# A change to a kernel

A Trainium2 kernel in raw Bass. Each change is traced through the code before it is run; then its result is given, and at the end why.

## The inputs

From the reference program:

~~~python
D_MODEL = 1024
BATCH = 1
SEQ = 512
DEPTH = 1
CONV_WIDTH = 512
CONV_KERNEL = 31
N_HEADS = 8
QK_NOPE_DIM = 64
QK_ROPE_DIM = 32
V_HEAD_DIM = 64
Q_LORA_RANK = 384
KV_LORA_RANK = 256
ROPE_THETA = 10000.0
Q_BLOCK = 128
QK_HEAD_DIM = QK_NOPE_DIM + QK_ROPE_DIM
MLA_WIDTH = N_HEADS * V_HEAD_DIM
D_FF = 2816
FFN_KERNEL = 3
N_BRANCHES = 2
NORM_EPS = 1e-6
IN_SPLITS = (2 * CONV_WIDTH, Q_LORA_RANK, KV_LORA_RANK, QK_ROPE_DIM, N_BRANCHES * D_MODEL)
D_IN = 2 * CONV_WIDTH + Q_LORA_RANK + KV_LORA_RANK + QK_ROPE_DIM + N_BRANCHES * D_MODEL
ATT_HEADS = 8
ATT_HEAD_DIM = 128
KV_LATENT = 256
IDX_HEADS = 8
IDX_DIM = 64
TOPK_MAX = 256
ATT_SCALE = ATT_HEAD_DIM ** -0.5
INDEX_SCALE = (IDX_HEADS ** -0.5) * (IDX_DIM ** -0.5)
DN_HEADS = 8
DN_DK = 128
DN_DV = 128
CONV_WIDTH_2 = 4
CHUNK = 64
N_GROUPS = 4
EXPERTS_PER_GROUP = 8
N_EXPERTS = N_GROUPS * EXPERTS_PER_GROUP
EXPERT_TOPK = 2
EXPERT_FF = 512
MOE_BLOCK = 128
LN_EPS = 1e-5
RMS_EPS = 1e-6
N_IN = sum(COL_SIZES)
def setup_inputs(seed=0):
    out = dict(first_inputs(seed))
    for name, value in second_inputs(seed + 1).items():
        if name != "x":
            out[name + "_2"] = value
    return out
def setup_inputs(seed=0):
    import zlib
    import numpy as np
    out = dict(_drawn_inputs(seed))
    spreads = {}
    factors = {'norm1_g': 4.662,
     'conv_dw_b': 3.056,
     'conv_ln_g': 4.217,
     'conv_ln_b': 4.872,
     'b_conv_out': 3.364,
     'q_norm_g': 8.0,
     'kv_norm_g': 8.0,
     'norm2_g': 3.224,
     'ffn_dw_b': 3.06,
     'b_ada_2': 3.941,
     'kv_norm_g_2': 8.0,
     'dn_norm_g_2': 26.552}
    for name, (base, spread) in spreads.items():
        noise = np.random.default_rng([zlib.crc32(name.encode()), seed]).standard_normal(out[name].shape)
        drawn = base * np.exp(spread * noise) if base else spread * noise
        out[name] = jnp.asarray(drawn.astype(out[name].dtype))
    for name, factor in factors.items():
        out[name] = (out[name] * factor).astype(out[name].dtype)
    return out
~~~

## The kernel

This version passes the check below. Parts that the changes do not touch are left out, as marked.

~~~python
from contextlib import ExitStack
import numpy as np
import concourse.bass as bass
from concourse import mybir
ACT = mybir.ActivationFunctionType
ALU = mybir.AluOpType
AX = mybir.AxisListType
F32 = mybir.dt.float32
I32 = mybir.dt.int32
BF16 = mybir.dt.bfloat16
U32 = mybir.dt.uint32
P = 128
S = 512
TT = S // P
D = 1024
DT = D // P
# ... lines 17 to 21 left out
FF = 2816
FT = FF // P
RING = 4
CHUNK = 16
PART = 32
BANKS = 8
SUM_SLOTS = 7
HALF_S = S // 2
# ... lines 30 to 36 stand in the diff
    def __init__(self):
        self.blocks = []
        self.jobs = []
        self.number = {}
        self.banks = {}
        self.held = {}
        self.holder = [None] * BANKS
        self.claimed = [0] * BANKS
        self.claims = 0
        self.pair_at = []
        self.pair_of = {}
        self.rotation(range(BANKS))
        self.emptied = {}
        self.count = {"act": 0, "dve": 0}
        self.first = {}
        self.last_user = {}
    def weights(self, blocks):
        at = len(self.blocks)
        self.blocks += blocks
        return at
    def align(self, n):
        while len(self.blocks) % CHUNK + n > CHUNK:
            self.blocks.append(None)
# ... lines 60 to 62 left out
    def claim(self, name, i, bank):
        self.banks[name, i] = bank
        self.held[name, i] = self.holder[bank]
        self.holder[bank] = (name, i)
        self.claims += 1
        self.claimed[bank] = self.claims
    def pair(self, first, second, blocks, between=lambda: None):
        self.align(CHUNK)
        at = self.weights(blocks[0] + blocks[1])
        bank = self.twins[0]
        self.twins = self.twins[1:] + [bank]
        for j, (name, i, engine) in enumerate((first, second)):
            self.pair_of[name, i] = len(self.pair_at)
            self.job(name, i, engine, shared=(at, CHUNK), bank=bank + j)
# ... lines 77 to 82 stand in the diff
            self.plain = self.plain[1:] + [bank]
        self.claim(name, i, bank)
        n = len(self.jobs)
        self.jobs.append((name, i, engine))
        self.number[name, i] = n
        self.count[engine] += 1
        self.emptied[name, i] = (engine, self.count[engine])
        if blocks is not None:
            at, many = self.weights(blocks), len(blocks)
        elif shared is not None:
            at, many = shared
        else:
            return
        self.first[name, i] = at
        for c in range(at // CHUNK, (at + many - 1) // CHUNK + 1):
            self.last_user[c] = n
def column_blocks(weight, rows, cols):
    return [(weight, k, cols) for k in range(rows // P)]
def span(a, n=P):
    return ("cols", a, n)
def make_plan():
# ... lines 104 to 106 left out
    while len(p.blocks) % CHUNK:
        p.blocks.append(None)
    return p
def plan_first(p):
# ... lines 111 to 143 left out
    for t in range(DT):
        p.pair(("g1", t, "act"), ("g2", t, "act"), [column_blocks("w_in", D, span(at + t * P)) for at in (g0, g0 + D)])
    p.rotation(range(BANKS))
    for t in range(DT):
        p.job("mo", t, "dve", column_blocks("w_mla_out", H1 * VD, span(t * P)))
# ... lines 149 to 152 left out
    for t in range(DT):
        p.job("co", t, "dve", column_blocks("w_conv_out", CW, span(t * P)))
    p.rotation((6, 7), (0, 2, 4))
    for t in range(0, DT, 2):
        p.pair(("wo", t, "dve"), ("wo", t + 1, "dve"), [column_blocks("w_out", D, span(i * P)) for i in (t, t + 1)])
    p.rotation(range(BANKS))
    p.job("ss2", 0, "act")
    p.job("fg", 0, "dve", column_blocks("w_ffn_up", D, span(0)))
    p.job("fu", 0, "dve", column_blocks("w_ffn_up", D, span(FF)))
    p.rotation((6, 7), (0, 2, 4))
# ... lines 163 to 171 stand in the diff
    if block is None:
        return out
    name, k, cols = block
    w = inputs[name]
    w = w.reshape(-1, w.shape[-1])[k * P:(k + 1) * P]
    kind = cols[0]
    if kind == "cols":
        c = w[:, cols[1]:cols[1] + cols[2]]
        out[:, :c.shape[1]] = c
    elif kind == "rope":
# ... lines 182 to 187 left out
    elif kind == "pair":
        out[:, :64] = w[:, cols[1]:cols[1] + 64]
        out[:, 64:] = w[:, cols[2]:cols[2] + 64]
    elif kind == "head":
        out[:, :w.shape[1]] = w
    elif kind == "small":
        for j, at in enumerate((C_WI, C_A, C_B)):
            out[:, 8 * j:8 * j + 8] = w[:, at:at + 8]
    elif kind == "v":
# ... lines 197 to 200 left out
def experts_array(inputs):
    gate, up = inputs["w_gate_2"][0], inputs["w_up_2"][0]
    half = EF // 2
    both = np.concatenate([gate[:, :, :half], up[:, :, :half], gate[:, :, half:], up[:, :, half:]], axis=2)
    out = np.zeros((NE, 3, P, PART * P), np.float32)
    for i, (w, tiles) in enumerate(((both[:, :D // 2], 4), (both[:, D // 2:], 4), (inputs["w_down_2"][0], 4))):
        out[:, i] = w.reshape(NE, tiles, P, -1).transpose(0, 2, 1, 3).reshape(NE, P, -1)
    return out
def stream_array(inputs, plan):
    n = len(plan.blocks) // CHUNK
    out = np.zeros((n, P, CHUNK, P), np.float32)
    for i, b in enumerate(plan.blocks):
# ... lines 213 to 218 stand in the diff
def vec_layout():
    at = 0
    for name, n in (("norm1_g", 8), ("conv_dw_w", CT * CK), ("conv_dw_b", CT), ("conv_ln_g", CT),
                    ("conv_ln_b", CT), ("b_conv_out", 8), ("q_norm_g", 3), ("kv_norm_g", 2),
                    ("norm2_g", 8), ("ffn_dw_w", 2 * FT * 3), ("ffn_dw_b", 2 * FT),
                    ("norm_f_g", 8), ("freq", 1), ("phase", 1), ("turn", 1),
                    ("b_ada_2", 48), ("kv_norm_g_2", 2), ("conv_w_2", 24 * 4),
# ... lines 226 to 230 left out
def vec_array(inputs):
    out = np.zeros((P, NVEC), np.float32)
# ... lines 233 to 235 left out
    def flat(name):
        return inputs[name].reshape(inputs[name].shape[-1])
    for name, n in (("norm1_g", 8), ("conv_dw_b", CT), ("conv_ln_g", CT), ("conv_ln_b", CT),
                    ("b_conv_out", 8), ("q_norm_g", 3), ("kv_norm_g", 2), ("norm2_g", 8),
                    ("ffn_dw_b", 2 * FT), ("norm_f_g", 8), ("b_ada_2", 48), ("kv_norm_g_2", 2),
                    ("dn_norm_g_2", 1)):
        put(name, columns(flat(name), n))
    put("conv_dw_w", inputs["conv_dw_w"][0].reshape(CK, CT, P).transpose(2, 1, 0).reshape(P, -1))
    put("ffn_dw_w", inputs["ffn_dw_w"][0].reshape(3, 2 * FT, P).transpose(2, 1, 0).reshape(P, -1))
    put("conv_w_2", inputs["conv_w_2"][0].reshape(4, 24, P).transpose(2, 1, 0).reshape(P, -1))
    put("ln_g_2", columns(inputs["ln_g_2"][0, 0], 8))
# ... lines 247 to 255 left out
class Core:
    def __init__(self, nc, ctx, plan, args):
        self.nc, self.ctx, self.plan, self.args = nc, ctx, plan, args
        self.sems = {}
        self.given = {"act": 0, "dve": 0}
        self.ps = ctx.enter_context(nc.psum_tensor("banks", [P, BANKS, 512], F32))
        self.ring = self.sb("ring", [P, 4 * PART * P])
        self.ident = self.sb("ident", [P, P])
        self.ones = self.sb("ones", [P, P])
        self.vecs = self.sb("vecs", [P, NVEC])
        self.cons = self.sb("cons", [P, 4 + DT])
        self.arena = self.sb("arena", [P, ARENA])
        self.small = self.sb("small", [P, SMALL])
        self.mod = self.sb("modulation", [P, MOD_TILES])
        self.route_w = self.sb("route_weights", [P, DT, NG + NE])
        self.route = self.view(RT_, ROUTE)
        rows = nc.dram_tensor("expert_rows", [NB * SLOTS, D], F32, kind="Internal").ap()
        results = nc.dram_tensor("expert_results", [NB * SLOTS, D], F32, kind="Internal").ap()
        self.x_spill = nc.dram_tensor("first_result", [P, TT, D], F32, kind="Internal").ap()
        self.mod_rows = nc.dram_tensor("modulation_rows", [6, D], F32, kind="Internal").ap()
        self.y_spill = nc.dram_tensor("attention_result", [P, DT, S], F32, kind="Internal").ap()
        self.xs_rows, self.y_rows = rows, results
        self.xs_blocks = rows.rearrange("(b p) n -> b p n", p=SLOTS)
        self.y_blocks = results.rearrange("(b p) n -> b p n", p=SLOTS)
    def sb(self, name, shape, dt=F32):
        return self.ctx.enter_context(self.nc.sbuf_tensor(name, shape, dt))
    def sem(self, name):
        if name not in self.sems:
            self.sems[name] = self.ctx.enter_context(self.nc.semaphore(name))
        return self.sems[name]
# ... lines 286 to 288 left out
    def view(self, at, *shape):
        n = int(np.prod(shape))
        assert at + n <= ARENA, (at, n)
        v = self.arena[:, at:at + n]
        if len(shape) == 2:
            return v.rearrange("p (a b) -> p a b", a=shape[0])
        if len(shape) == 3:
            return v.rearrange("p (a b c) -> p a b c", a=shape[0], b=shape[1])
        return v
    def bank(self, name, i):
        return self.ps[:, self.plan.banks[name, i], :]
    def reused(self, name, i):
        return self.plan.held[name, i] is not None
    def bank_free(self, name, i):
        return self.put_away(*self.plan.held[name, i])
    def finished(self, name, i):
        return self.sem("job_done"), self.plan.number[name, i] + 1
    def put_away(self, name, i):
        who, value = self.plan.emptied[name, i]
# ... lines 308 to 314 stand in the diff
    def summed(self, n, j):
        o = 2 * PART * P + (3 * n + j) % SUM_SLOTS * 512
        return self.ring[:, o:o + 512]
    def aside(self, n):
        o = 2 * PART * P + SUM_SLOTS * 512 + n % 2 * HALF_S
        return self.ring[:, o:o + HALF_S]
    def mixed(self, at=None):
        v = self.ring[:, 3 * PART * P:4 * PART * P] if at is None else self.arena[:, at:at + PART * P]
        return v.rearrange("p (j k s) -> p j k s", j=4, k=4)
    def emptied(self, who, name, i):
        self.given[who] += 1
        assert self.plan.emptied[name, i] == (who, self.given[who]), (name, i, who)
        return self.sem("emptied_" + who)
ARENA = 34936 + 64
X_, H_, BIG_ = 0, 4096, 8192
U_ = BIG_ + FT * S
CV_ = U_ + CT * (S + CK - 1)
C_ = CV_ + CT * S
SQ_ = C_ + 3072
RS_ = SQ_ + 4 * S
TAB_ = RS_ + S
TMP_ = TAB_ + S
O_ = TMP_ + 6 * S
SM_ = O_ + 2048
HG_ = BIG_
HR_ = U_
# ... lines 341 to 352 stand in the diff
    s1, s2, s4 = (c.summed(n, j) for j in range(3))
    v.wait_ge(*c.landed(at))
    if n >= 2:
        v.wait_ge(c.sem("pair_second"), n - 1)
    v.tensor_tensor(s1, w21, w22, ALU.add)
    v.drain()
    v.tensor_tensor(s2, s1, w11, ALU.subtract)
    v.tensor_tensor(w21, w11, w21, ALU.subtract)
    v.drain()
    v.tensor_tensor(s4, w12, s2, ALU.subtract).then_inc(c.sem("weight_sums"), 1)
def moving_sums(c, v, rows, mixed):
    b11, b12, b21, b22 = (rows[:, 4 * k:4 * k + 4, s * HALF_S:(s + 1) * HALF_S] for k in range(2) for s in range(2))
    t1, t2, t3, t4 = (mixed[:, j] for j in range(4))
    v.tensor_tensor(t1, b12, b11, ALU.subtract).then_inc(c.sem("moving_sums"), 1)
    v.tensor_tensor(t3, b22, b12, ALU.subtract).then_inc(c.sem("moving_sums"), 1)
    v.drain()
    v.tensor_tensor(t2, b22, t1, ALU.subtract).then_inc(c.sem("moving_sums"), 1)
    v.drain()
    v.tensor_tensor(t4, b21, t2, ALU.subtract).then_inc(c.sem("moving_sums"), 1)
class Halves:
    def __init__(self, c, first, second, rows, mixed, sums):
        self.c, self.first, self.second = c, first, second
        self.n = c.plan.pair_of[first]
        self.at = c.plan.pair_at[self.n]
        self.rows, self.mixed, self.sums = rows, mixed, sums
        a, b = c.bank(*first), c.bank(*second)
        self.c11, self.c12 = a[:, 0:HALF_S], a[:, HALF_S:S]
        self.c21, self.c22 = b[:, 0:HALF_S], b[:, HALF_S:S]
def pair_product(pe, out, weights, moving, first=False):
    for k in range(4):
        m = pe.matmul(out, weights[:, k * P:(k + 1) * P], moving[:, k, :], start=first and k == 0, stop=k == 3,
                      skip_group_check=True)
    return m
def pair_opens(c, pe, h, fresh):
    for name, i in (h.first, h.second):
        if c.reused(name, i):
            pe.wait_ge(*c.bank_free(name, i))
    if fresh:
        half = c.ones[:, :].bitcast(BF16)
# ... lines 392 to 395 left out
    pe.wait_ge(c.sem("moving_sums"), h.sums + 1)
    pair_product(pe, h.c12, c.summed(h.n, 0), h.mixed[:, 0]).then_inc(c.sem("pair_opened"), 1)
def pair_second(c, pe, h):
    pe.wait_ge(c.sem("pair_seeded"), h.n + 1)
    pe.wait_ge(c.sem("moving_sums"), h.sums + 3)
    pair_product(pe, h.c22, c.summed(h.n, 1), h.mixed[:, 1])
    pair_product(pe, h.c11, c.weight(h.at + 4, 4), h.rows[:, 4:8, 0:HALF_S]).then_inc(c.sem("pair_second"), 1)
def pair_third(c, pe, h):
    pe.wait_ge(c.sem("pair_upper"), h.n + 1)
    pair_product(pe, h.c22, c.weight(h.at + 8, 4), h.mixed[:, 2]).then_inc(c.sem("pair_third"), 1)
    pair_product(pe, h.c12, c.summed(h.n, 2), h.rows[:, 4:8, HALF_S:S]).then_inc(c.sem("job_done"), 1)
def pair_closes(c, pe, h):
    pe.wait_ge(c.sem("pair_lower"), h.n + 1)
    pe.wait_ge(c.sem("moving_sums"), h.sums + 4)
    pair_product(pe, h.c21, c.weight(h.at + 12, 4), h.mixed[:, 3]).then_inc(c.sem("job_done"), 1)
# ... lines 411 to 428 left out
def pair_seeds(c, a, h):
    a.wait_ge(c.sem("pair_opened"), h.n + 1)
    a.activation(h.c22, h.c11, ACT.Copy)
    a.activation(c.aside(h.n), h.c12, ACT.Copy).then_inc(c.sem("pair_seeded"), 1)
def pair_upper(c, v, h):
    v.wait_ge(c.sem("pair_second"), h.n + 1)
    v.tensor_tensor(h.c12, h.c22, c.aside(h.n), ALU.add).then_inc(c.sem("pair_upper"), 1)
def pair_lower(c, v, h):
    v.wait_ge(c.sem("pair_third"), h.n + 1)
    v.tensor_copy(h.c21, h.c22)
    v.tensor_tensor(h.c22, h.c22, c.aside(h.n), ALU.add).then_inc(c.sem("pair_lower"), 1)
def first_pe(c, pe):
# ... lines 441 to 448 left out
    squares = [0, 0]
    def gemm(name, i, rhs, tiles, ready=None, since=0):
        if c.reused(name, i):
            pe.wait_ge(*c.bank_free(name, i))
        bank, at = c.bank(name, i), c.plan.first[name, i]
        for k in range(tiles):
            if k == 0 or (at + k) % CHUNK == 0:
                pe.wait_ge(*c.landed(at + k))
            if ready:
                pe.wait_ge(c.sem(ready), since + k + 1)
            m = pe.matmul(bank, c.weight(at + k), rhs(k), start=k == 0, stop=k == tiles - 1)
        m.then_inc(c.sem("job_done"), 1)
    def column_sum(name, k, tiles):
        if k == 0 and c.reused(name, 0):
            pe.wait_ge(*c.bank_free(name, 0))
        squares[0] += 1
        pe.wait_ge(c.sem("squares"), squares[0])
        m = pe.matmul(c.bank(name, 0), c.ones[:, :], sq[:, k % 4, :], start=k == 0, stop=k == tiles - 1)
        m.then_inc(c.sem("job_done") if k == tiles - 1 else sq_used, 1)
# ... lines 468 to 490 left out
    for t in range(TT):
        pe.wait_ge(*c.bank_free("v", t))
        bank = c.bank("v", t)
        pe.wait_ge(*c.landed(c.plan.first["v", t]))
# ... lines 495 to 497 left out
        m.then_inc(c.sem("job_done"), 1)
# ... lines 499 to 501 left out
    for i in range(n + 2):
        if i < n:
            hd, t = i // TT, i % TT
            pe.wait_ge(*c.bank_free("sc", i))
# ... lines 506 to 508 left out
            pe.matmul(bank, qT[0:96, hd, t * P:(t + 1) * P], kT[0:96, hd, :], start=True, stop=True) \
                .then_inc(c.sem("job_done"), 1)
        if 1 <= i <= n:
            pe.wait_ge(*c.bank_free("pt", i - 1))
# ... lines 513 to 516 left out
            m.then_inc(c.sem("job_done"), 1)
        if i >= 2:
            j = i - 2
            hd = j // TT
            pe.wait_ge(*c.bank_free("pv", j))
# ... lines 522 to 526 left out
            m.then_inc(c.sem("job_done"), 1)
    for t in range(TT):
        pe.wait_ge(*c.bank_free("ot", t))
        bank = c.bank("ot", t)
# ... lines 531 to 533 left out
        m.then_inc(c.sem("job_done"), 1)
    pairs_pe(c, pe, gate_pairs(c))
    pe.wait_ge(*c.put_away("ot", TT - 1))
    for t in range(DT):
        gemm("mo", t, lambda k: oT[:, k, :], TT)
        if t == MEAN_AT:
            pe.wait_ge(*c.bank_free("cmean", 0))
# ... lines 541 to 544 left out
            m.then_inc(c.sem("job_done"), 1)
        if t == VAR_AT:
            column_sums("cvar", CT)
    for t in range(DT):
        gemm("co", t, lambda k: cv[:, k, :], CT, ready=None if t else "cn")
    def wo_squares(j):
        for t in (2 * j - 2, 2 * j - 1):
            if t >= 0:
                column_sum("ss2", t, DT)
    pe.wait_ge(*c.put_away("co", TT - 1))
    pairs_pe(c, pe, out_pairs(c), 0, wo_squares)
    for k in (DT - 2, DT - 1):
        column_sum("ss2", k, DT)
# ... lines 558 to 567 stand in the diff
    x, h = c.view(X_, DT, S), c.view(H_, DT, S)
    qc, kvc, kr = c.view(C_, 3, S), c.view(C_ + 3 * S, 2, S), c.view(C_ + 5 * S, S)
    qT, kT, v = c.view(BIG_, H1, S), c.view(BIG_ + 4096, H1, S), c.view(BIG_ + 8192, TT, S)
    sq, tmp, rstd = c.view(SQ_, 4, S), c.view(TMP_, 6, S), c.view(RS_, S)
    prob, probT = c.view(TMP_, 2, S), c.view(TMP_ + 2 * S, 2, S)
    o, oT, cv = c.view(O_, TT, S), c.view(C_, TT, S), c.view(CV_, CT, S)
    nmax, rsum = c.view(SM_, 4), c.view(SM_ + 4, 4)
    eps = c.cons[:, 0:1]
    used = [0]
    def squares(source, tiles, before=lambda k: None, tables=False):
        for k in range(tiles):
            if tables and k == tiles - 1:
                a.activation(nmax[:, 3:4], eps, ACT.Sqrt)
            before(k)
            if k >= 4:
                used[0] += 1
                a.wait_ge(c.sem("squares_used"), used[0])
            a.activation(sq[:, k % 4, :], source(k), ACT.Square).then_inc(c.sem("squares"), 1)
        used[0] += tiles - 1 - max(tiles - 4, 0)
    def root(name, width, out=None):
        a.wait_ge(*c.finished(name, 0))
        bank = c.bank(name, 0)
        a.activation(rstd if out is None else out, bank, ACT.Sqrt, bias=eps, scale=1.0 / width) \
# ... lines 591 to 596 left out
    a.activation(c.view(TAB_, S)[64:P], c.view(TAB_, S)[64:P], ACT.Sin).then_inc(c.sem("table"), 1)
# ... lines 598 to 602 left out
        bank = c.bank("cgate", t)
# ... lines 604 to 606 left out
    for t in range(3):
        a.wait_ge(*c.finished("qc", t))
        bank = c.bank("qc", t)
        a.activation(sq[:, t, :], bank, ACT.Square).then_inc(c.sem("squares"), 1)
        a.activation(qc[:, t, :], bank, ACT.Copy).then_inc(c.emptied("act", "qc", t), 1)
    used[0] += 2
    a.wait_ge(c.sem("h1"), 2 * DT)
    for t in range(2):
        a.wait_ge(*c.finished("kvc", t))
        bank = c.bank("kvc", t)
        a.activation(kvc[:, t, :], bank, ACT.Copy).then_inc(c.emptied("act", "kvc", t), 1)
    root("ssq", QR)
    a.drain()
    for t in range(2):
        a.activation(sq[:, t, :], kvc[:, t, :], ACT.Square).then_inc(c.sem("squares"), 1)
# ... lines 622 to 625 left out
        bank = c.bank("uq", i)
        a.activation(qT[0:NOPE, i, :], bank[0:NOPE], ACT.Copy, scale=(NOPE + ROPE) ** -0.5) \
            .then_inc(c.sem("q_plain"), 1)
    for i in range(H1 // 2):
        a.wait_ge(*c.finished("uk", i))
        bank = c.bank("uk", i)
        a.activation(kT[0:NOPE, 2 * i, :], bank[0:64], ACT.Copy)
        a.activation(kT[0:NOPE, 2 * i + 1, :], bank[64:P], ACT.Copy).then_inc(c.emptied("act", "uk", i), 1)
    for t in range(TT):
        a.wait_ge(*c.finished("v", t))
        bank = c.bank("v", t)
        a.activation(v[:, t, :], bank, ACT.Copy).then_inc(c.emptied("act", "v", t), 1)
    for rows in (c.xs_blocks, c.y_blocks[NE - LAST:NB]):
        a.dma_start(rows, c.args["zeros"].to_broadcast([rows.shape[0], SLOTS, D])).then_inc(c.sem("zeroed"), 16)
    n = H1 * TT
    a.wait_ge(c.sem("kvn"), 2)
    for i in range(n + 1):
# ... lines 643 to 650 left out
        if i >= 1 and i % 2:
# ... lines 652 to 656 left out
            a.activation(probT[:, j % 2, :], bank, ACT.Copy).then_inc(c.emptied("act", "pt", j), 1)
    for t in range(TT):
        a.wait_ge(*c.finished("ot", t))
        bank = c.bank("ot", t)
# ... lines 661 to 678 left out
    a.activation(tmp[:, 4, :], c.bank("cmean", 0), ACT.Copy, scale=1.0 / CW).then_inc(c.emptied("act", "cmean", 0), 1)
    squares(lambda k: cv[:, k, :], CT, lambda k: a.wait_ge(c.sem("centred"), k + 1))
# ... lines 681 to 693 left out
    squares(lambda k: x[:, k, :], DT, output_tile, True)
    a.wait_ge(c.sem("scaled"), CT)
    root("ss2", D)
    def middle_tap(name, t):
        f = t if name == "fg" else t + FT
# ... lines 699 to 704 left out
        a.activation(tmp[:, 2 * (t % 2) + f // FT, :], c.bank(name, t), ACT.Identity, bias=c.vec("ffn_dw_b", f),
# ... lines 706 to 710 left out
    pair_seeds(c, a, ups[0])
    middle_tap("fg", 0)
    for t in range(1, FT):
        middle_tap("fu", t - 1)
        gate_silu(t - 1)
        if t + 1 < FT:
            pair_seeds(c, a, ups[t])
# ... lines 718 to 724 stand in the diff
    x, h = c.view(X_, DT, S), c.view(H_, DT, S)
    qc, kvc, kr = c.view(C_, 3, S), c.view(C_ + 3 * S, 2, S), c.view(C_ + 5 * S, S)
    qT = c.view(BIG_, H1, S)
    u, cv = c.view(U_, CT, S + CK - 1), c.view(CV_, CT, S)
    tmp, rstd, tab = c.view(TMP_, 6, S), c.view(RS_, S), c.view(TAB_, S)
    rstd_kv = c.view(TMP_ + 2 * S, S)
    probT, o = c.view(TMP_ + 2 * S, 2, S), c.view(O_, TT, S)
    mg, act = c.view(BIG_, DT, S), c.view(BIG_, FT, S)
# ... lines 733 to 755 left out
    v.tensor_scalar(tab[64:P], ang, -float(np.float32(3.1415925)), None, ALU.max).then_inc(c.sem("angle"), 1)
# ... lines 757 to 773 left out
        bank = c.bank("cval", t)
# ... lines 775 to 804 left out
    bank = c.bank("kr", 0)
# ... lines 806 to 814 left out
        bank = c.bank("uq", i)
# ... lines 816 to 856 left out
    for t in range(DT):
        v.wait_ge(*c.finished("mo", t))
        bank = c.bank("mo", t)
        v.wait_ge(*c.put_away("g2", t))
        v.tensor_tensor(mg[:, t, :], bank, mg[:, t, :], ALU.mult).then_inc(c.emptied("dve", "mo", t), 1)
        if t == MEAN_AT:
            v.wait_ge(*c.put_away("cmean", 0))
            for k in range(CT):
                v.tensor_tensor(cv[:, k, :], cv[:, k, :], tmp[:, 4, :], ALU.subtract).then_inc(c.sem("centred"), 1)
# ... lines 866 to 872 left out
    t1, t2, t3, t4 = (c.mixed()[:, i] for i in range(4))
    for t in range(DT):
        v.wait_ge(*c.finished("co", t))
        bank = c.bank("co", t)
# ... lines 877 to 883 left out
        left, right = mg[:, t, 0:HALF_S], mg[:, t, HALF_S:S]
        if t < 4:
            m = v.tensor_tensor(t1[:, k, :], right, left, ALU.subtract)
            if last:
                m.then_inc(c.sem("moving_sums"), 1)
        else:
            m = v.tensor_tensor(t3[:, k, :], right, mg[:, k, HALF_S:S], ALU.subtract)
            if last:
                m.then_inc(c.sem("moving_sums"), 1)
            m = v.tensor_tensor(t2[:, k, :], right, t1[:, k, :], ALU.subtract)
            if last:
                m.then_inc(c.sem("moving_sums"), 1)
            v.drain()
            m = v.tensor_tensor(t4[:, k, :], left, t2[:, k, :], ALU.subtract)
            if last:
                m.then_inc(c.sem("moving_sums"), 1)
# ... lines 900 to 928 left out
    moving_sums(c, v, h, c.mixed())
    rescale("fg")
    def outer_taps(name, t):
        j = 0 if name == "fg" else 1
        w = VECS["ffn_dw_w"][0] + 3 * (t + j * FT)
        out = tmp[:, 2 * (t % 2) + j, :]
        v.wait_ge(*c.finished(name, t))
        bank = c.bank(name, t)
# ... lines 937 to 941 left out
    def gated(t):
# ... lines 943 to 946 left out
        late = MOD_TILES - 2 * EARLY_MOD
        for _ in range(min(late, late * (t + 1) // (FT - 3)) - min(late, late * t // (FT - 3))):
            next(ada)
        if t == FT - 3:
            for _ in ada:
                pass
    outer_taps("fg", 0)
    for t in range(1, FT):
# ... lines 955 to 973 stand in the diff
    for k in range(DT):
        v.scalar_tensor_tensor(h[:, k, :], x[:, k, :], c.cons[:, 4 + k:5 + k], rstd, ALU.mult, ALU.mult) \
            .then_inc(c.sem("final_scaled"), 1)
    for name in ("ki", "qi"):
        v.wait_ge(*c.finished(name, 0))
        v.tensor_tensor(c.bank(name, 0), c.bank(name, 0), rstd, ALU.mult).then_inc(c.sem("raw_scaled"), 1)
    v.wait_ge(*c.finished("kb", 0))
# ... lines 981 to 994 left out
NE, NG, EG, EF = 32, 4, 8, 512
# ... lines 996 to 1014 left out
BLK = 32
# ... lines 1016 to 1173 left out
def sums(c, pe, name, tiles, source, counted, squares, used=True):
    pe.wait_ge(*c.bank_free(name[0], name[1]))
    bank = c.bank(name[0], name[1])
    for k in range(tiles):
        squares[0] += 1
        pe.wait_ge(c.sem(counted), squares[0])
        m = pe.matmul(bank, c.ones[:, :], source(k), start=k == 0, stop=k == tiles - 1)
        m.then_inc(c.sem("job_done") if k == tiles - 1 else c.sem("squares2_used"), 1)
def second_pe(c, pe):
# ... lines 1183 to 1188 left out
    done = c.sem("job_done")
    squares = [0]
    def gemm(name, i, rhs, tiles, ready=None):
        if c.reused(name, i):
            pe.wait_ge(*c.bank_free(name, i))
        bank, at = c.bank(name, i), c.plan.first[name, i]
        for k in range(tiles):
            if k == 0 or (at + k) % CHUNK == 0:
                pe.wait_ge(*c.landed(at + k))
            if ready:
                pe.wait_ge(c.sem(ready), k + 1)
            m = pe.matmul(bank, c.weight(at + k), rhs(k), start=k == 0, stop=k == tiles - 1)
        m.then_inc(c.sem("job_done"), 1)
# ... lines 1202 to 1205 left out
    pe.wait_ge(*c.bank_free("kb", 0))
# ... lines 1207 to 1211 left out
    m.then_inc(done, 1)
    for t in range(1, 4):
        gemm("qi", t, lambda k: h[:, k, :], DT, ready="h" if t == 1 else None)
    for t in range(TT):
        pe.wait_ge(*c.bank_free("sm", t))
        bank = c.bank("sm", t)
        pe.wait_ge(*c.landed(c.plan.first["sm", t]))
# ... lines 1219 to 1221 left out
        m.then_inc(done, 1)
# ... lines 1223 to 1226 left out
    for i in range(3 * IH):
        t, hd = 1 + i // IH, i % IH
        r = 64 * (hd % 2)
        pe.wait_ge(*c.bank_free("is", i))
        bank = c.bank("is", i)
        pe.wait_ge(*c.put_away("qi", hd // 2))
        pe.matmul(bank[:, 0:(t + 1) * P], qi[r:r + 64, hd // 2, t * P:(t + 1) * P], ki[r:r + 64, 0:(t + 1) * P],
                  start=True, stop=True).then_inc(done, 1)
# ... lines 1235 to 1239 left out
    for i in range(2 * TT):
        f, t = i // TT, i % TT
        pe.wait_ge(*c.bank_free("vh", i))
        bank = c.bank("vh", i)
        pe.wait_ge(*c.landed(c.plan.first["vh", i]))
# ... lines 1245 to 1247 left out
        m.then_inc(done, 1)
    n = HA * TT
    for i in range(n + 2):
        if i < n:
            t, hd = i // HA, i % HA
            pe.wait_ge(*c.bank_free("s2", i))
# ... lines 1254 to 1256 left out
            pe.matmul(bank[:, 0:(t + 1) * P], qa[:, hd, t * P:(t + 1) * P], kh[:, hd, 0:(t + 1) * P],
                      start=True, stop=True).then_inc(done, 1)
        if 1 <= i <= n:
            j = i - 1
            pe.wait_ge(*c.bank_free("p2", j))
# ... lines 1262 to 1265 left out
            m.then_inc(done, 1)
        if i >= 2:
            j = i - 2
            t, hd = j // HA, j % HA
            pe.wait_ge(*c.bank_free("o2", j))
# ... lines 1271 to 1276 left out
            m.then_inc(done, 1)
            if hd == HA - 1:
                for f in range(2):
                    pe.wait_ge(*c.bank_free("y2", 2 * t + f))
# ... lines 1281 to 1285 left out
                    m.then_inc(done, 1)
        if turns_x(i):
            j = i // 4
            pe.wait_ge(*c.bank_free("xt", j))
# ... lines 1290 to 1295 left out
            m.then_inc(done, 1)
# ... lines 1297 to 1302 left out
    def each(name, b, f):
        pe.wait_ge(*c.bank_free(name, b))
        bank = c.bank(name, b)
        for j, hd in enumerate(heads(b)):
            m = f(bank[:, j * P:(j + 1) * P], j, hd)
        m.then_inc(done, 1)
# ... lines 1309 to 1316 left out
    for i, t in enumerate(DC_ORDER):
        gemm("dc", t, lambda k: h[:, k, :], DT)
        if 2 <= i < 18:
            u = DC_ORDER[i - 2]
            pe.wait_ge(*c.bank_free("l2", u))
            bank = c.bank("l2", u)
            squares[0] += 1
            pe.wait_ge(c.sem("squares2"), squares[0])
# ... lines 1325 to 1327 left out
            m.then_inc(done, 1)
        if i == 3:
            pe.wait_ge(c.sem("masks"), 1)
            pe.wait_ge(*c.bank_free("G", 0))
# ... lines 1332 to 1336 left out
            m.then_inc(done, 1)
# ... lines 1338 to 1405 left out
    pairs_pe(c, pe, mix_pairs(c, SECOND_SUMS), closed=turn_o)
    pe.wait_ge(*c.put_away("bd", DT - 1))
    htok = c.view(HTOK_, TT, D)
    def out_gemm(i):
        t, f = i // 2, i % 2
        pe.wait_ge(*c.bank_free("wo2", i))
        bank, at = c.bank("wo2", i), c.plan.first["wo2", i]
# ... lines 1413 to 1417 left out
        m.then_inc(done, 1)
    def turn_h3(t):
        for f in range(2):
            pe.wait_ge(*c.bank_free("ht", 2 * t + f))
# ... lines 1422 to 1426 left out
            m.then_inc(done, 1)
    def router(t):
        pe.wait_ge(*c.bank_free("rt", t))
        bank, turned = c.bank("rt", t), h3_turned(c, t)
# ... lines 1431 to 1435 left out
        m.then_inc(done, 1)
# ... lines 1437 to 1448 left out
    pe.wait_ge(*c.bank_free("rank", 0))
# ... lines 1450 to 1455 left out
    m.then_inc(done, 1)
def h3_turned(c, t):
    return c.view(H_ + t % 2 * D, DT, P)
def second_act(c, a):
# ... lines 1460 to 1466 left out
    sem = c.sem
    def put(name, i, out, func=ACT.Copy, cols=512, **kw):
        a.wait_ge(*c.finished(name, i))
        bank = c.bank(name, i)
# ... lines 1471 to 1483 left out
        bank = c.bank("sm", t)
# ... lines 1485 to 1489 left out
    for t in range(2):
        a.wait_ge(*c.finished("ck", t))
        bank = c.bank("ck", t)
        a.activation(sq[:, t, :], bank, ACT.Square).then_inc(sem("squares2"), 1)
        a.activation(ck[:, t, :], bank, ACT.Copy).then_inc(c.emptied("act", "ck", t), 1)
# ... lines 1495 to 1517 left out
    for i in range(n + 2):
# ... lines 1519 to 1534 left out
        if i >= 2 and (i - 2) % HA == HA - 1:
            t = (i - 2) // HA
            for f in range(2):
                a.wait_ge(*c.finished("y2", 2 * t + f))
                bank = c.bank("y2", 2 * t + f)
                a.activation(yT[:, 4 * f:4 * f + 4, t * P:(t + 1) * P], bank.rearrange("p (j q) -> p j q", j=4),
                             ACT.Copy).then_inc(c.emptied("act", "y2", 2 * t + f), 1)
# ... lines 1542 to 1557 left out
    def expand(b):
# ... lines 1559 to 1561 left out
        for at, of in ((Y0_, YC_), (X0_, XC_)):
            out = c.view(at + 512 * (b % 2), 4, P)
            blocks = c.view(of, BLK, 32).rearrange("p s h -> p h s")
# ... lines 1565 to 1568 left out
    for i, t in enumerate(DC_ORDER):
        a.wait_ge(*c.finished("dc", t))
        bank = c.bank("dc", t)
        w = VECS["conv_w_2"][0] + 4 * t
        if i == 8:
            for half in range(2):
                a.wait_ge(c.sem(f"x_spilled{half}"), 32)
        if i >= 16:
            a.wait_ge(c.sem("q_decayed"), i - 15)
        a.activation(qkv[:, t, :], bank, ACT.Copy, scale=c.vecs[:, w + 3:w + 4]).then_inc(sem("last_tap"), 1)
# ... lines 1579 to 1616 left out
    for t in range(TT):
        pair, ahead = (2 * t, 2 * t + 1), (2 * t + 2, 2 * t + 3)
        for b in pair:
# ... lines 1620 to 1622 left out
            a.activation(c.view(V_, DH, S)[:, g0:g0 + 4, t * P:(t + 1) * P], bank.rearrange("p (j q) -> p j q", j=4),
                         ACT.Copy).then_inc(c.emptied("act", "vn", b), 1)
# ... lines 1625 to 1645 left out
    def activated(key):
        name, i = key
        if name in outs:
            put(name, i, outs[name][:, i, :], ACT.Silu if name == "z" else ACT.Sigmoid)
# ... lines 1650 to 1679 left out
def second_dve(c, v):
# ... lines 1681 to 1685 left out
    sm, sem = c.small, c.sem
# ... lines 1687 to 1790 left out
        bank = c.bank("gb", b)
# ... lines 1792 to 1800 left out
        bank = c.bank("kk", b)
# ... lines 1802 to 1808 left out
        bank = c.bank("qk", b)
# ... lines 1810 to 1836 left out
    for i, t in enumerate(DC_ORDER):
# ... lines 1838 to 1842 left out
        bank = c.bank("dc", t)
# ... lines 1844 to 1851 left out
        if i == 4:
            v.wait_ge(*c.put_away("G", 0))
            v.tensor_tensor(sm[:, ET_S:ET_S + 32], last, cum, ALU.subtract).then_inc(sem("powers"), 1)
# ... lines 1855 to 2033 left out
def second_pool(c, g):
# ... lines 2035 to 2054 left out
    for half in range(2):
        g.wait_ge(c.sem(f"x_spilled{half}"), 32)
# ... lines 2057 to 2154 left out
def modulation_pool(c, g):
    g.dma_start(c.view(ADA_, D), c.args["c"].to_broadcast([P, D])).then_inc(c.sem("condition_in"), 16)
    for i in range(MOD_TILES):
        if i >= 4:
            g.wait_ge(c.sem("ada_used"), i - 3)
        g.dma_start(c.view(ADA_ + (2 + i % 4) * D, D), c.args["w_adaT"][i]).then_inc(c.sem(f"ada{i % 4}"), 16)
# ... lines 2161 to 2172 left out
def route_dve(c, v):
# ... lines 2174 to 2214 left out
    v.tensor_tensor(ex[:, 16:20], m2, m1, ALU.subtract).then_inc(c.sem("route_exp"), 1)
# ... lines 2216 to 2222 left out
    bank = c.bank("rank", 0)
# ... lines 2224 to 2268 left out
    be = T(RT_BE, OVER + 1)
# ... lines 2270 to 2276 left out
    v.tensor_copy(c.small[0:1, BLK_S:BLK_S + OVER + 1].bitcast(I32), be[0:1]).then_inc(c.sem("blocks"), 1)
# ... lines 2278 to 2337 left out
def expert_products(c, pe, n, b, xsT, landed, last, turned=None, half=None):
    out = c.ps[:, GU_BANK + b, :]
    for part in range(2):
# ... lines 2341 to 2349 left out
        if part == 0 and half:
            m.then_inc(half, 1)
# ... lines 2352 to 2372 left out
def over_count(c, engine):
    engine.wait_ge(c.sem("blocks"), 1)
# ... lines 2375 to 2382 left out
def load_expert(c, sp, n, part):
    sp.dma_start(expert_place(c, n, part), c.args["experts"][n, part]).then_inc(c.sem(f"expert{part}_{n % 3}"), 16)
# ... lines 2385 to 2429 left out
def experts_pe(c, pe):
# ... lines 2431 to 2459 left out
    def down(n):
# ... lines 2461 to 2507 left out
def experts_act(c, a):
    def rows(p, side):
# ... lines 2510 to 2512 left out
        bank = c.ps[:, T_BANK + side, :].rearrange("p (k e s) -> p k e s", k=4, e=2)
        for e in range(2):
            a.activation(turned_view(c, (2 * p + e) % 4)[:, :, side * SLOTS:(side + 1) * SLOTS], bank[:, :, e, :],
                         ACT.Copy).then_inc(c.sem("rows_copied"), 1)
# ... lines 2517 to 2536 left out
    for e in range(LAST):
        a.wait_ge(c.sem("turned"), e + 1)
        a.activation(c.view(GT_ + 512 * e, 512), c.ps[:, T_BANK + e, :], ACT.Copy).then_inc(c.sem("turned_copied"), 1)
# ... lines 2540 to 2654 left out
def final_act(c, a):
    fin = c.small[:, FIN_S:FIN_S + 20]
    a.activation(fin[:, 8:9], c.cons[:, 1:2], ACT.Sqrt)
    for t in range(TT):
# ... lines 2659 to 2661 left out
        a.activation(z, sum_bank(c, t), ACT.Copy, accum_out=fin[:, 12 + t:13 + t])
        a.drain()
        a.activation(fin[:, t:t + 1], fin[:, 12 + t:13 + t], ACT.Copy, scale=-1.0 / D).then_inc(c.sem("mean_known"), 1)
# ... lines 2665 to 2680 left out
        v.scalar_tensor_tensor(z, y1, fin[:, 16 + t:17 + t], lnb, ALU.mult, ALU.add).then_inc(c.sem("finished"), 1)
# ... lines 2682 to 2689 left out
def final_sp(c, sp):
    sp.wait_ge(c.sem("gathered"), NE)
    for at, name in ((LNG_, "ln_g_row"), (LNB_, "ln_b_row")):
        sp.dma_start(c.view(at, D), c.args[name].to_broadcast([P, D])).then_inc(c.sem("norm_rows"), 16)
    for t in range(TT):
        sp.wait_ge(c.sem("finished"), t + 1)
        sp.dma_start(c.args["out"][t * P:(t + 1) * P, :], c.view(Z_ + t * D, D)).then_inc(c.sem("stored"), 16)
    sp.wait_ge(c.sem("stored"), 16 * TT)
def constants_pool(c, g):
    g.memset(c.cons[:, 0:1], EPS)
    g.memset(c.view(U_, CT * (S + CK - 1)), 0.0).then_inc(c.sem("pads"), 1)
# ... lines 2701 to 2704 left out
def program(nc, plan, args):
    with ExitStack() as ctx:
# ... lines 2707 to 2738 left out
        def _(sp):
            x = c.view(X_, DT, S)
            for k in range(2):
                sp.dma_start(x[:, 4 * k:4 * k + 4, :], args["xT"][:, 4 * k:4 * k + 4, :]).then_inc(c.sem("x"), 16)
            sp.dma_start(c.vecs[:, :], args["vecs"]).then_inc(c.sem("vectors"), 16)
            sp.dma_start(c.view(TMP_ + 2 * S, S).bitcast(I32), args["positions"].to_broadcast([P, S])) \
                .then_inc(c.sem("positions"), 16)
            for at, name in ((NALOG_S, "a_log"), (DTB_S, "dt_bias")):
                sp.dma_start(c.small[:, at:at + 32], args[name].to_broadcast([P, 32])) \
                    .then_inc(c.sem("decay_params"), 16)
            sp.dma_start(c.route_w[:, :, :], args["route"]).then_inc(c.sem("route_weights"), 16)
            load_weights(c, sp)
            experts_sp(c, sp)
            final_sp(c, sp)
def kernel(**inputs):
    import concourse.bacc as _bacc
    from concourse.bass_utils import run_bass_kernel_spmd as _run
    inputs = {k: np.asarray(v) for k, v in inputs.items()}
    route = np.concatenate([inputs["w_route_grp_2"][0], inputs["w_route_exp_2"][0]], axis=1)
    plan = make_plan()
    arrays = {
# ... lines 2760 to 2765 stand in the diff
        "a_log": np.tile(inputs["a_log_2"], (1, TT)),
        "dt_bias": np.tile(inputs["dt_bias_2"], (1, TT)),
        "zeros": np.zeros((1, SLOTS, D), np.float32),
        "experts": experts_array(inputs),
        "route": route.reshape(DT, P, NG + NE).transpose(1, 0, 2),
        "ln_g_row": inputs["ln_g_2"][:, 1],
        "ln_b_row": inputs["ln_b_2"][:, 1],
    }
    arrays = {k: np.ascontiguousarray(a) for k, a in arrays.items()}
    nc = _bacc.Bacc("TRN2", target_bir_lowering=False, num_devices=1)
    args = {k: nc.dram_tensor("in_" + k, a.shape, mybir.dt.from_np(a.dtype), kind="ExternalInput").ap()
            for k, a in arrays.items()}
    args["out"] = nc.dram_tensor("out_0", (S, D), F32, kind="ExternalOutput").ap()
    program(nc, plan, args)
    r = _run(nc, [{"in_" + k: a for k, a in arrays.items()}], core_ids=[0])
    return r.results[0]["out_0"].reshape(1, S, D)
~~~

## The check

Each version is built for the chip and then run in the instruction-level simulator with its race detector on. The run must end, and the outputs must be finite and agree with the reference within bounds. A version can fail by a data race, a semaphore race, a deadlock, NaN or inf, wrong values, a read of memory that it has not written, or a refusal by the build. The simulator fills memory that was never written with NaN and refuses most reads of bytes that still belong to an earlier tile.

## Change 1, to the kernel above

~~~diff
--- before.py
+++ after.py
@@ -30,7 +30,9 @@
 EPS = 1e-6
 TWO_PI = 2.0 * np.pi
 MEAN_AT, VAR_AT = 1, 4
-GATE_SUMS, OUT_SUMS, UP_SUMS, SECOND_SUMS = 0, 4, 8, 12
+GATE_SUMS, OUT_SUMS, UP_SUMS, DOWN_SUMS, SECOND_SUMS = 0, 4, 8, 12, 16
+DOWN_PAIRS, DOWN_K = 4, 11
+A21, A22, A11, A12 = range(4)
 TAP_ROUNDS = 2
 EARLY_MOD = 3
 class Plan:
@@ -77,6 +79,11 @@
             if j == 0:
                 between()
         self.pair_at.append(at)
+    def three_banks(self, first, second, bank):
+        self.job(*first, bank=bank)
+        self.claim(first[0] + "_right", first[1], bank + 1)
+        self.emptied[first[0] + "_right", first[1]] = self.emptied[first[:2]]
+        self.job(*second, bank=bank + 2)
     def job(self, name, i, engine, blocks=None, shared=None, bank=None):
         if bank is None:
             bank = self.plain[0]
@@ -163,9 +170,14 @@
     for t in range(1, FT):
         p.pair(("fg", t, "dve"), ("fu", t, "dve"),
                [column_blocks("w_ffn_up", D, span(at + t * P)) for at in (0, FF)])
+    p.align(CHUNK)
+    p.down_at = len(p.blocks) // CHUNK
+    assert p.down_at % RING == 0
+    for j in range(DOWN_PAIRS):
+        p.three_banks(("fd", 2 * j, "dve"), ("fd", 2 * j + 1, "dve"), 3 * (j % 2))
+    for i in range(RING):
+        p.last_user[p.down_at - RING + i] = p.number["fd", 5 if i < 2 else 7]
     p.rotation(range(BANKS))
-    for t in range(DT):
-        p.job("fd", t, "dve", column_blocks("w_ffn_down", FF, span(t * P)))
     p.job("ssf", 0, "act")
 def block_array(inputs, block):
     out = np.zeros((P, P), np.float32)
@@ -213,6 +225,13 @@
         if b is not None:
             out[i // CHUNK, :, i % CHUNK] = block_array(inputs, b)
     return out.reshape(n, P, CHUNK * P)
+def down_array(inputs):
+    w = inputs["w_ffn_down"]
+    w = w.reshape(w.shape[-2:]).reshape(2, DOWN_K, P, DOWN_PAIRS, 2, P)
+    out = np.zeros((DOWN_PAIRS, 4, P, DOWN_K, P), np.float32)
+    for g, (half, tile) in {A11: (0, 0), A12: (1, 0), A21: (0, 1), A22: (1, 1)}.items():
+        out[:, g] = w[half, :, :, :, tile].transpose(2, 1, 0, 3)
+    return out.reshape(DOWN_PAIRS, 4, P, DOWN_K * P)
 def columns(a, tiles):
     return a.reshape(tiles, P).T
 VECS = {}
@@ -308,7 +327,18 @@
         return self.sem("emptied_" + who), value
     def landed(self, at):
         n = at // CHUNK
-        return self.sem(f"weights{n % RING}"), 16 * (n // RING + 1)
+        return self.sem(f"weights{n % RING}"), 16 * (n // RING + 1 + (DOWN_PAIRS if n >= self.plan.down_at else 0))
+    def down_landed(self, j, g):
+        return self.sem(f"weights{g}"), 16 * (self.plan.down_at // RING + 1 + j)
+    def down_weight(self, j, g):
+        o = (j % 2 * 4 + g) * DOWN_K * P
+        return self.ring[:, o:o + DOWN_K * P]
+    def down_summed(self, i):
+        return self.view(U_ + 4096 + i * DOWN_K * P, DOWN_K * P)
+    def down_mixed(self, i):
+        if i == 0:
+            return self.ring[:, 3 * PART * P:3 * PART * P + DOWN_K * HALF_S].rearrange("p (k s) -> p k s", k=DOWN_K)
+        return self.view((H_, TAB_, TAB_ + DOWN_K * HALF_S)[i - 1], DOWN_K, HALF_S)
     def weight(self, at, n=1):
         o = at % (RING * CHUNK) * P
         return self.ring[:, o:o + n * P]
@@ -341,12 +371,99 @@
 G1_ = BIG_ + 4096
 def load_weights(c, sp):
     for n in range(len(c.plan.blocks) // CHUNK):
+        if n == c.plan.down_at:
+            load_down(c, sp)
+            sp.wait_ge(c.sem("down_sums"), 3 * DOWN_PAIRS - 2)
         if n >= RING:
             sp.wait_ge(c.sem("job_done"), c.plan.last_user[n - RING] + 1)
         if n == c.plan.first["ga", 0] // CHUNK:
             first_experts(c, sp)
         o = n % RING * CHUNK * P
         sp.dma_start(c.ring[:, o:o + CHUNK * P], c.args["stream"][n]).then_inc(c.sem(f"weights{n % RING}"), 16)
+def load_down(c, sp):
+    for j in range(DOWN_PAIRS):
+        for g in range(4):
+            if j == 0:
+                sp.wait_ge(*c.finished("fu", FT - (4, 3, 2, 2)[g]))
+            elif j == 1:
+                sp.wait_ge(*c.finished("fu", FT - 1))
+            else:
+                sp.wait_ge(*c.finished("fd", 2 * j - 3))
+            if j:
+                sp.wait_ge(*c.down_landed(j - 1, g))
+            sp.dma_start(c.down_weight(j, g), c.args["down"][j, g]).then_inc(c.sem(f"weights{g}"), 16)
+class Down:
+    def __init__(self, c, j):
+        b = c.bank("fd", 2 * j + 1)
+        self.c11, self.c12 = c.bank("fd", 2 * j)[:, 0:HALF_S], c.bank("fd_right", 2 * j)[:, 0:HALF_S]
+        self.c21, self.c22 = b[:, 0:HALF_S], b[:, HALF_S:S]
+def down_product(pe, out, weights, moving, first=False, ready=lambda k: None):
+    for k in range(DOWN_K):
+        ready(k)
+        m = pe.matmul(out, weights[:, k * P:(k + 1) * P], moving[:, k, :], start=first and k == 0,
+                      stop=k == DOWN_K - 1, skip_group_check=True)
+    return m
+def down_pe(c, pe, act, closed):
+    done, sums, moving = c.sem("down_products"), c.sem("down_sums"), c.sem("moving_sums")
+    def activated(k):
+        pe.wait_ge(c.sem("act"), k + 1)
+    for j in range(DOWN_PAIRS):
+        d = Down(c, j)
+        for name, i in (("fd", 2 * j), ("fd_right", 2 * j), ("fd", 2 * j + 1)):
+            pe.wait_ge(*c.bank_free(name, i))
+        pe.wait_ge(*c.down_landed(j, A11))
+        down_product(pe, d.c11, c.down_weight(j, A11), act[:, 0:DOWN_K, 0:HALF_S], True,
+                     activated if j == 0 else lambda k: None).then_inc(done, 1)
+        pe.wait_ge(sums, 3 * j + 1)
+        pe.wait_ge(moving, DOWN_SUMS + 1)
+        down_product(pe, d.c12, c.down_summed(0), c.down_mixed(0), True).then_inc(done, 1)
+        pe.wait_ge(c.sem("down_seeded"), 2 * j + 1)
+        pe.wait_ge(sums, 3 * j + 2)
+        pe.wait_ge(moving, DOWN_SUMS + 2)
+        down_product(pe, d.c22, c.down_summed(1), c.down_mixed(1)).then_inc(done, 1)
+        pe.wait_ge(c.sem("act"), FT)
+        pe.wait_ge(*c.down_landed(j, A12))
+        down_product(pe, d.c11, c.down_weight(j, A12), act[:, DOWN_K:FT, 0:HALF_S]).then_inc(done, 1)
+        pe.wait_ge(c.sem("down_halves"), 2 * j + 1)
+        pe.wait_ge(moving, DOWN_SUMS + 3)
+        down_product(pe, d.c22, c.down_weight(j, A21), c.down_mixed(2)).then_inc(done, 1)
+        pe.wait_ge(sums, 3 * j + 3)
+        down_product(pe, d.c12, c.down_weight(j, A12), act[:, DOWN_K:FT, HALF_S:S]).then_inc(c.sem("job_done"), 1)
+        pe.wait_ge(c.sem("down_halves"), 2 * j + 2)
+        pe.wait_ge(moving, DOWN_SUMS + 4)
+        down_product(pe, d.c21, c.down_weight(j, A22), c.down_mixed(3)).then_inc(c.sem("job_done"), 1)
+        closed(j)
+def down_seeds(c, a, j):
+    d = Down(c, j)
+    a.wait_ge(c.sem("down_products"), 5 * j + 1)
+    a.activation(d.c22, d.c11, ACT.Copy).then_inc(c.sem("down_seeded"), 1)
+    a.wait_ge(c.sem("down_products"), 5 * j + 2)
+    a.activation(c.aside(j), d.c12, ACT.Copy).then_inc(c.sem("down_seeded"), 1)
+def down_upper(c, v, j):
+    d = Down(c, j)
+    v.wait_ge(c.sem("down_products"), 5 * j + 3)
+    v.wait_ge(c.sem("down_seeded"), 2 * j + 2)
+    v.tensor_tensor(d.c12, d.c22, c.aside(j), ALU.add).then_inc(c.sem("down_halves"), 1)
+def down_lower(c, v, j):
+    d = Down(c, j)
+    v.wait_ge(c.sem("down_products"), 5 * j + 5)
+    v.tensor_copy(d.c21, d.c22)
+    v.tensor_tensor(d.c22, d.c22, c.aside(j), ALU.add).then_inc(c.sem("down_halves"), 1)
+def down_first_sum(c, v, j):
+    for g in (A21, A22):
+        v.wait_ge(*c.down_landed(j, g))
+    v.tensor_tensor(c.down_summed(0), c.down_weight(j, A21), c.down_weight(j, A22), ALU.add) \
+        .then_inc(c.sem("down_sums"), 1)
+def down_next_sums(c, v, j):
+    v.wait_ge(*c.down_landed(j, A11))
+    w11, w21 = c.down_weight(j, A11), c.down_weight(j, A21)
+    v.drain()
+    v.tensor_tensor(c.down_summed(1), c.down_summed(0), w11, ALU.subtract)
+    v.tensor_tensor(w21, w11, w21, ALU.subtract).then_inc(c.sem("down_sums"), 1)
+def down_last_sum(c, v, j):
+    v.wait_ge(c.sem("down_products"), 5 * j + 4)
+    w12 = c.down_weight(j, A12)
+    v.tensor_tensor(w12, w12, c.down_summed(1), ALU.subtract).then_inc(c.sem("down_sums"), 1)
 def weight_sums(c, v, n):
     at = c.plan.pair_at[n]
     w11, w12, w21, w22 = (c.weight(at + 4 * j, 4) for j in range(4))
@@ -558,10 +675,11 @@
     gemm("fg", 0, lambda k: h[:, k, :], DT, ready="h2")
     gemm("fu", 0, lambda k: h[:, k, :], DT, ready="h2", since=DT)
     pairs_pe(c, pe, up_pairs(c))
-    for t in range(DT):
-        gemm("fd", t, lambda k: act[:, k, :], FT, ready=None if t else "act")
-        if t >= 2:
-            column_sum("ssf", t - 2, DT)
+    def down_squares(j):
+        for t in (2 * j - 2, 2 * j - 1):
+            if t >= 0:
+                column_sum("ssf", t, DT)
+    down_pe(c, pe, act, down_squares)
     for k in (DT - 2, DT - 1):
         column_sum("ssf", k, DT)
 def first_act(c, a):
@@ -718,7 +836,11 @@
         middle_tap("fg", t)
     middle_tap("fu", FT - 1)
     gate_silu(FT - 1)
-    squares(lambda k: x[:, k, :], DT, lambda k: a.wait_ge(*c.put_away("fd", k)), True)
+    def down_tile(k):
+        if k % 2 == 0:
+            down_seeds(c, a, k // 2)
+        a.wait_ge(*c.put_away("fd", k))
+    squares(lambda k: x[:, k, :], DT, down_tile, True)
     a.wait_ge(c.sem("h2"), 2 * DT)
     root("ssf", D)
 def first_dve(c, v):
@@ -955,19 +1077,46 @@
         pair_upper(c, v, ups[t - 1])
         outer_taps("fu", t - 1)
         gated(t - 1)
+        if t == FT - 1:
+            down_first_sum(c, v, 0)
         pair_lower(c, v, ups[t - 1])
         outer_taps("fg", t)
         if t + 2 < FT:
             weight_sums(c, v, ups[t + 1].n)
     outer_taps("fu", FT - 1)
     gated(FT - 1)
-    for t in range(DT):
+    b11, b12, b21, b22 = (act[:, DOWN_K * k:DOWN_K * (k + 1), n * HALF_S:(n + 1) * HALF_S]
+                          for k in range(2) for n in range(2))
+    t1, t2, t3, t4 = (c.down_mixed(i) for i in range(4))
+    moved = c.sem("moving_sums")
+    v.tensor_tensor(t1, b12, b11, ALU.subtract).then_inc(moved, 1)
+    down_next_sums(c, v, 0)
+    v.drain()
+    v.tensor_tensor(t2, b22, t1, ALU.subtract).then_inc(moved, 1)
+    v.tensor_tensor(t3, b22, b12, ALU.subtract).then_inc(moved, 1)
+    v.drain()
+    def down_tile(t):
         v.wait_ge(*c.finished("fd", t))
-        bank = c.bank("fd", t)
-        v.tensor_tensor(x[:, t, :], x[:, t, :], bank, ALU.add).then_inc(c.emptied("dve", "fd", t), 1)
+        if t % 2:
+            v.tensor_tensor(x[:, t, :], x[:, t, :], c.bank("fd", t), ALU.add).then_inc(c.emptied("dve", "fd", t), 1)
+        else:
+            left, right = c.bank("fd", t)[:, 0:HALF_S], c.bank("fd_right", t)[:, 0:HALF_S]
+            v.tensor_tensor(x[:, t, 0:HALF_S], x[:, t, 0:HALF_S], left, ALU.add)
+            v.tensor_tensor(x[:, t, HALF_S:S], x[:, t, HALF_S:S], right, ALU.add).then_inc(c.emptied("dve", "fd", t), 1)
         v.drain()
         v.tensor_scalar(c.view(HR_, DT, S)[:, t, :], x[:, t, :], c.cons[:, 4 + t:5 + t], None, ALU.mult) \
             .then_inc(c.sem("raw"), 1)
+    for j in range(DOWN_PAIRS):
+        down_upper(c, v, j)
+        if j == 0:
+            v.tensor_tensor(t4, b21, t2, ALU.subtract).then_inc(moved, 1)
+        down_last_sum(c, v, j)
+        down_lower(c, v, j)
+        if j + 1 < DOWN_PAIRS:
+            down_first_sum(c, v, j + 1)
+            down_next_sums(c, v, j + 1)
+        down_tile(2 * j)
+        down_tile(2 * j + 1)
     v.wait_ge(*c.put_away("ssf", 0))
     v.reciprocal(rstd, rstd)
     v.drain()
@@ -2760,6 +2909,7 @@
         "xT": inputs["x"][0].T.reshape(DT, P, S).transpose(1, 0, 2),
         "vecs": vec_array(inputs),
         "stream": stream_array(inputs, plan),
+        "down": down_array(inputs),
         "positions": inputs["positions"],
         "c": inputs["c_2"],
         "w_adaT": inputs["w_ada_2"][0].T.reshape(MOD_TILES, P, D),
~~~

### Trace

1. Hunks in order.
- Constants: `DOWN_SUMS` 12, `SECOND_SUMS` 16, `DOWN_K` 11.
- `three_banks`: claims three PSUM banks per down pair.
- Plan: `fd` leaves the stream; `down_at` and four `last_user` entries are set.
- `down_array`: new DRAM input.
- `landed`, `down_weight`, `down_summed`, `down_mixed`: ring and arena views.
- `load_weights`/`load_down`: SP traffic on `weights0..3`.
- `Down`, `down_pe`, `down_seeds`, `down_upper`, `down_lower`, three sum functions: semaphores `down_products`, `down_sums`, `down_seeded`, `down_halves`.
- `first_pe`, `first_act`, `first_dve`: call sites.
- `kernel`: the array.

2. Plan arithmetic. `assert p.down_at % RING == 0`: would it fire? An estimate from the dimensions: the w_in, q, k and v blocks make 152, aligned to 160, or 10 chunks. Gate pairs add 8, `mo` and `co` 4, `wo` 4, the first `fg`/`fu` 1, the 21 up pairs 21. Total 48, divisible by 4. Some of those lines are left out, but the sum fits. Chunks for fu18, fu19, fu20, fu21 then sit in ring slots 0, 1, 2, 3.

3. Ring overlap. Stream slots are 2048 floats each, 0..8192. Sums are 8192..11776, `aside` 11776..12288, `mixed` from 12288. Down weights of even j take 0..5632, of odd j 5632..11264; both stop before `aside`. For j=0: g=0 is in slot 0 (waits fu18), g=1 in slots 0-1 (fu19), g=2 in slots 1-2 (fu20), g=3 in slot 2 (fu20). For j=1, fu21 is awaited, so slots 2, 3 and the old sums are dead. j=2 waits fd1, j=3 waits fd3. All hold.

4. Semaphore `weights3`: may the j=0, g=3 load start while chunk fu21 is still landing on `weights3`? Its wait is fu20 only. DVE runs `weight_sums(c, v, ups[t + 1].n)` at t=19, which is pair 21, and waits `c.landed(at)`. Only afterwards comes `pair_upper` of pair 20, and `pair_third` waits `pair_upper`. So fu20's `job_done` implies chunk fu21 has landed. Closed. Later loads wait `down_landed(j - 1, g)`.

5. Leaving the block. `sp.wait_ge(c.sem("down_sums"), 3 * DOWN_PAIRS - 2)` is 10, the first sum of j=3, which follows landing of (3,A21) and (3,A22), that is `weights0` and `weights1`. Slots 0 and 1 need fd5 (j=2 bytes); slots 2 and 3 need fd7. The `last_user` entries say exactly that, and fd7 implies `weights2` and `weights3` landed. `landed` adds 4 for n at or past `down_at`. Counts match.

6. Arena. `U_`=19456; `HR_` ends at 23552, where `down_summed(0)` starts; `down_summed(1)` ends at 26368, before `SQ_`=26744. `down_mixed(1)` is 4096..6912 in `h`; DVE writes it after `outer_taps("fu", FT - 1)`, so PE has finished with `h`. `down_mixed(2)` is 29304..32120 and (3) is 32120..34936, ending at `SM_`. They cover `tmp`; t3 and t4 are written by DVE after `gated(21)`. Does the modulation buffer overlap? `ADA_` is left out, but `for _ in ada: pass` ends that work at gated(19), before `down_first_sum(c, v, 0)` at t=21. Early writes of the second part's Pool code are left out and cannot be judged.

7. Banks. Up pairs 19, 20, 21 used banks 2/3, 4/5, 0/1. Pair j=0 takes 0, 1, 2; j=1 takes 3, 4, 5; then again. Each waits its holder; `fd_right` shares `fd`'s emptied count, whose increment sits on the second of two adds, after both banks are read. `ssf` must not take 0..5; the rotation lines are left out. `claimed` suggests oldest first, which gives bank 6 or 7.

8. Written-bits. c22 and c21 are seeded by ACT and DVE, then accumulated without start. The Trainium skill's PSUM page says engine writes do not set the bits, so they must stand already. Bank 2 was the first bank of pair 19: c11 and c12 matmuls covered both halves. Bank 5 was the second bank of pair 20, where c21 and c22 matmuls wrote every column. No start occurs in banks 2 or 5 during the down block. c11 (bank 0/3) and c12 (bank 1/4) start in separate banks, so neither clears the other.

9. Bank conflicts, one pair. ACT seed 1 reads bank 0 and writes bank 2 while PE is in bank 1. Seed 2 reads bank 1 while PE is in 2 or 0. `down_upper` needs products 5j+3 and seeds 2j+2, and uses banks 2 and 1 while PE is in 0. `down_lower` uses bank 2 while PE is in 1; product 7 waits `down_halves` 2j+2. `down_tile(2j)` reads 0 and 1 while PE is in 2. No shared bank.

10. Algebra. s1=w21+w22, s2=s1-w11, w21'=w11-w21, w12'=w12-s2; t1=b12-b11, t2=b22-t1, t3=b22-b12, t4=b21-t2. c11=w11·b11+w12·b21. c22 passes through c11+s2·t2, gives c12 with s1·t1 plus w12'·b22, then adds w21'·t3, gives c21 plus w22·t4. This is the Winograd form. In `down_array` the axes (k,p,j,c) transpose to (j,p,k,c), and A12 is half 1, tile 0: right.

11. In-place sums. A12 is overwritten only after `down_products` 5j+4, the product that reads it raw. `down_summed(0)` of j+1 is written after 5j+5. The `v.drain()` in `down_next_sums` stands between summed(0) and its reader; the drains around t2 stand between t1, t2 and their readers, and those in `down_tile` between `x` and its reader. `moving_sums` counts 13, 14, 15, 16 match t1..t4. Each DVE add has at most one PSUM input.

12. `aside` slot 0. Pair 21's `pair_lower` read precedes the moving sum that product 2 waits on, and ACT writes after product 2. For j=2, ACT has passed `put_away("fd", 3)`, later than `down_lower(0)`. Ordered.

13. Deadlock over ACT. k=0 runs seeds(0) and waits fd0; DVE reaches it after sums of j=1, whose load waited only fu21. k=2 runs seeds(1); PE's `closed(0)` does nothing. `closed(1)` needs squares 0 and 1, done. k=4 seeds(2) follows `closed(1)`; k=6 seeds(3) follows `closed(2)`, which needs squares 2 and 3, done. The four waits for `squares_used` are met in turn. Loads j=2 and j=3 wait fd1 and fd3, both given before DVE asks. No cycle.

14. Weighing. No printed line yields a fault. The riskiest new access is the g=3 load over a semaphore whose previous load is one pair ahead; `v.wait_ge(*c.landed(at))` in `weight_sums` closes it. Next is the startless accumulation in banks 2 and 5, closed by step 8. What remains open is unseen use of the arena by Pool and the bank of `ssf`. The forecast is that the version passes.

Verdict before the run: it passes the check (chance of passing: 80 in 100).

### Result

The version passed the check. It also gave the right result on a Trainium2 chip.

## Why change 1 passed

A near version failed with a semaphore race:

~~~text
SemaphoreRace: SP (I-14086) increments semaphore 104:weights0 from 256 to 272 and is not ordered after DVE (I-11187)'s wait for it >= 256, which can be met by SP (I-14075) (incremented it to 256) and also by this update: on hardware the wait may pass after either.
~~~

From that version to this one:

~~~diff
--- before.py
+++ after.py
@@ -374,4 +374,5 @@
         if n == c.plan.down_at:
             load_down(c, sp)
+            sp.wait_ge(c.sem("down_sums"), 3 * DOWN_PAIRS - 2)
         if n >= RING:
             sp.wait_ge(c.sem("job_done"), c.plan.last_user[n - RING] + 1)
@@ -1097,6 +1098,10 @@
     def down_tile(t):
         v.wait_ge(*c.finished("fd", t))
-        bank = c.bank("fd", t)
-        v.tensor_tensor(x[:, t, :], x[:, t, :], bank, ALU.add).then_inc(c.emptied("dve", "fd", t), 1)
+        if t % 2:
+            v.tensor_tensor(x[:, t, :], x[:, t, :], c.bank("fd", t), ALU.add).then_inc(c.emptied("dve", "fd", t), 1)
+        else:
+            left, right = c.bank("fd", t)[:, 0:HALF_S], c.bank("fd_right", t)[:, 0:HALF_S]
+            v.tensor_tensor(x[:, t, 0:HALF_S], x[:, t, 0:HALF_S], left, ALU.add)
+            v.tensor_tensor(x[:, t, HALF_S:S], x[:, t, HALF_S:S], right, ALU.add).then_inc(c.emptied("dve", "fd", t), 1)
         v.drain()
         v.tensor_scalar(c.view(HR_, DT, S)[:, t, :], x[:, t, :], c.cons[:, 4 + t:5 + t], None, ALU.mult) \
~~~

The near version broke where SP leaves the down weights and resumes the stream on the same semaphores.

By step 2's count `down_at` is 48 chunks, so `down_landed(3, A21)` is 16 × (12 + 1 + 3) = 256 on `weights0`. The next stream chunk raises it to 272. DVE's wait for 256 is likely the one in `down_first_sum` for j=3.

Without the added line, SP waits after the j=3 loads only for `job_done` of fd5 before that chunk. fd5 belongs to j=2, and its last product needs `down_lower` of j=2, which DVE runs before `down_first_sum` of j=3. So fd5 orders neither the j=3 load's landing nor DVE's wait. That matches the message: the wait "can be met by" the update to 256 "and also by this update".

`sp.wait_ge(c.sem("down_sums"), 3 * DOWN_PAIRS - 2)` waits for 10. The tenth increment is the first sum of j=3, after DVE's waits on `weights0` and `weights1`. For `weights2` and `weights3`, fd7 serves: PE waits there itself, and its wait for sum 11 follows DVE's A11 wait.

The second hunk mends something else, which the message does not report: even tiles now take their right half from `fd_right`, the bank of `c12`.

The rule is the message's. The Trainium skill's DMA page gives the hazard on the chip: two DMAs in flight on one semaphore can fill a count before the first has landed. No chip run of the near version is shown; this version was run on one, and was right.

The trace in hindsight. Step 5 decided it: it recounts 10, ties it to `weights0` and `weights1`, and gives `weights2` and `weights3` to fd7. The 256 in the message fits step 2's 48 chunks.

Step 10 is false in "c22 passes through c11+s2·t2": the seed follows product 1, so it is w11·b11 + s2·t2; w12·b21 is added to c11 later.

Step 13 is false in "whose load waited only fu21": the j=1 load also waits `down_landed(0, g)`.

Step 14 ranked the j=0, g=3 load as riskiest; the near run puts a proven risk at the exit from the block.

Steps 2, 6 and 7 leaned on left-out lines. The pass settles, for the simulator, the assertion, Pool's use of the arena and the bank of `ssf`.

To carry over. When two DMA streams take turns on one semaphore, check that the issuer's wait before the second stream's first increment follows the landing of the first stream's last load, through its own wait for that count or through the other engine's wait for it; a job that used older data does not by itself give that order.
